# A change to a kernel

A Trainium2 kernel in raw Bass. Each change is traced through the code before it is run; then its result is given, and at the end why.

## The inputs

From the reference program:

~~~python
D_MODEL = 2048
BATCH = 1
SEQ = 256
DEPTH = 2
CHUNK = 64
N_A = DEPTH // 2
N_B = DEPTH - N_A
CONV_WIDTH = 31
SB_HEADS = 16
SB_HEAD_DIM = D_MODEL // SB_HEADS
Q_BLOCK = 128
PEER_HEADS = 8
N_KEYS = 128
N_EXPERTS = N_KEYS * N_KEYS
PEER_TOPK = 16
D_QUERY = 256
D_QHALF = D_QUERY // 2
TOKEN_BLOCK = 128
ALPHA = (2.0 * DEPTH) ** 0.25
DEEPNORM_BETA = (8.0 * DEPTH) ** -0.25
LN_EPS = 1e-5
kernel_name = "yoco_conformer_stickbreaking_peer"
_drawn_inputs = setup_inputs
def setup_inputs(seed: int = 0) -> dict:
    key = jax.random.key(seed)
    ks = jax.random.split(key, 20)
    D = D_MODEL
    f32 = jnp.float32
    nrm = lambda k, shape, scale: jax.random.normal(k, shape, f32) * scale
    return {
        "x": jax.random.normal(ks[0], (BATCH, SEQ, D), f32),
        "conv_w_in": nrm(ks[1], (N_A, D, 2 * D), D ** -0.5),
        "conv_b_in": nrm(ks[2], (N_A, 2 * D), 0.02),
        "conv_w_dw": nrm(ks[3], (N_A, CONV_WIDTH, 1, D), CONV_WIDTH ** -0.5),
        "conv_b_dw": nrm(ks[4], (N_A, D), 0.02),
        "conv_ln_g": 1.0 + nrm(ks[5], (N_A, D), 0.02),
        "conv_ln_b": nrm(ks[6], (N_A, D), 0.02),
        "conv_w_out": nrm(ks[7], (N_A, D, D), D ** -0.5 * DEEPNORM_BETA),
        "conv_b_out": nrm(ks[8], (N_A, D), 0.02),
        "attn_w_kv": jnp.concatenate([
            nrm(ks[9], (D, D), D ** -0.5),
            nrm(ks[10], (D, D), D ** -0.5 * DEEPNORM_BETA)], axis=1),
        "attn_w_q": nrm(ks[11], (N_B, D, D), D ** -0.5),
        "attn_w_o": nrm(ks[12], (N_B, D, D), D ** -0.5 * DEEPNORM_BETA),
        "peer_w_q": nrm(ks[13], (DEPTH, D, PEER_HEADS * D_QUERY), D ** -0.5),
        "peer_sub_keys": nrm(ks[14], (DEPTH, PEER_HEADS, 2, N_KEYS, D_QHALF), D_QHALF ** -0.5),
        "peer_u": nrm(ks[15], (DEPTH, N_EXPERTS, D), D ** -0.5),
        "peer_v": nrm(ks[16], (DEPTH, N_EXPERTS, D), DEEPNORM_BETA),
        "ln_g": 1.0 + nrm(ks[17], (DEPTH, 2, D), 0.02),
        "ln_b": nrm(ks[18], (DEPTH, 2, D), 0.02),
    }
def setup_inputs(seed=0):
    import zlib
    import numpy as np
    out = dict(_drawn_inputs(seed))
    spreads = {}
    factors = {}
    for name, (base, spread) in spreads.items():
        noise = np.random.default_rng([zlib.crc32(name.encode()), seed]).standard_normal(out[name].shape)
        drawn = base * np.exp(spread * noise) if base else spread * noise
        out[name] = __import__('jax').numpy.asarray(drawn.astype(out[name].dtype))
    for name, factor in factors.items():
        out[name] = (out[name] * factor).astype(out[name].dtype)
    return out
~~~

## The kernel

This version passes the check below. Parts that the changes do not touch are left out, as marked.

~~~python
from contextlib import ExitStack
import concourse.bass as bass
from concourse import mybir
F32 = mybir.dt.float32
F32R = mybir.dt.float32r
U32 = mybir.dt.uint32
F8 = mybir.dt.float8e4
ALU = mybir.AluOpType
ACT = mybir.ActivationFunctionType
AX_X = mybir.AxisListType.X
P = 128
LN_EPS = 1e-5
TOPK = 16
RING = 4
U_RING = 8
TURNED = (0, 4)
G_RING = 6
D_RING = 4
BATCH = 4
SETS = 4
PAIR = 2
FIRST_ADDS = 32
OPEN_GATHERS = 48
# ... lines 24 to 36 stand in the diff
PILOT = 4
CH_GROUPS = ((0, 1), (1, 4), (4, 8), (8, 12), (12, 16))
def build(nc, x, conv_w_in, conv_b_in, conv_w_dw, conv_b_dw, conv_ln_g, conv_ln_b, conv_w_out, conv_b_out,
          attn_w_kv, attn_w_q, attn_w_o, peer_w_q, peer_sub_keys, peer_u, peer_v, ln_g, ln_b, out):
    _, S, D = x.shape
    KC = D // P
    TB = S // P
    W = conv_w_dw.shape[1]
    PAD = W - 1
    HEADS = D // P
    LAYERS, PH, _, NKEY, DQ = peer_sub_keys.shape
    HC = PH * 2
    NEXP = peer_u.shape[1]
    SLOTS = PH * TOPK
    GROUPS = SLOTS // U_RING
    RING_GROUPS = TB * GROUPS - 1
    DOTTED = [s for s in range(U_RING) if s not in TURNED]
    NT, ND = len(TURNED), len(DOTTED)
    HALF = D // 2
    TILES = TB * SLOTS
# ... lines 57 to 63 left out
    def route_steps(kind, heads):
        return {"keys": 10 * heads, "pairs": 1 + 5 * heads, "part": PART_STEPS, "logits": 1, "gate": 3}[kind]
# ... lines 66 to 68 left out
    def part_done(tb, first):
        return route_at("part", tb, first) + PART_STEPS
    ROUTE_STEPS = sum(route_steps(r[0], r[3] - r[2]) for r in ROUTING)
    Q = D // 512
    PANELS = 8
    assert TB == 2 and KC == 16 and Q == 4 and NKEY == P and DQ == P and HC == KC and EARLY == U_RING
    P_OUT, P_WQ = 2 * PANELS, [3 * PANELS, 8 * PANELS]
    P_K, P_V, P_Q, P_O = 4 * PANELS, 5 * PANELS, 6 * PANELS, 7 * PANELS
    HALVES = 2 * PANELS
    CHUNK_STEPS = W + 2
    def first_half(n):
        return 2 * (n - P_OUT)
    IN_HALVES = 2 * P_OUT
    U_OUT, U_WQ = first_half(P_OUT), [first_half(n) for n in P_WQ]
    U_K, U_V, U_Q, U_O = first_half(P_K), first_half(P_V), first_half(P_Q), first_half(P_O)
    TOKEN_MAJOR = (range(U_OUT, U_OUT + HALVES), range(U_V, U_V + HALVES), range(U_O, U_O + HALVES))
    with ExitStack() as ctx:
        def sb(name, shape, dt=F32):
            return ctx.enter_context(nc.sbuf_tensor(name, shape, dt))
        def sem(name):
            return ctx.enter_context(nc.semaphore(name))
        ps = ctx.enter_context(nc.psum_tensor("ps", [P, 8, 512], F32))
        x_tok = sb("x_tok", [P, TB, D])
        ln_rows_at = nc.sbuf_base
        ln_rows = sb("ln_rows", [P, 2, D])
# ... lines 94 to 96 left out
        ring = sb("ring", [P, RING, 2 * D])
        work_at = nc.sbuf_base
        work = sb("work", [P, 20480])
# ... lines 100 to 130 left out
        w_hi = nc.alloc_sbuf_tensor_at("w_hi", [P, 2, D], F32R, offset=ring_at + 4 * 2 * 2 * D)
        w_lo = nc.alloc_sbuf_tensor_at("w_lo", [P, 2, D], F32R, offset=ring_at + 4 * 3 * 2 * D)
# ... lines 133 to 143 left out
        def view(at, *shape):
# ... lines 145 to 147 left out
            v = work[:, at:at + n]
# ... lines 149 to 165 left out
        bias_row = view(11300, D)
# ... lines 167 to 172 left out
        score = view(4096, 2, TB, HC // 2 * NKEY)
        pair_s = view(17408, 2, TOPK * TOPK)
        u_chan = view(18432, 2, KC // 2, P)
        mean_ones = view(19500, P)
        pilot_ones = view(19700, P)
        iota_i = view(19900, P).bitcast(mybir.dt.int32)
        hot = view(16384, SLOTS // 2, TOPK)
        sk_raw = view(16384, HC, P)
        sk_t = view(8192, HC, P)
        k_t = view(0, HEADS, S)
        v_tok = view(4096, TB, D)
        q_t = view(8192, HEADS, S)
        AW = S + P
        att = view(16384, 5, AW)
        soft = view(16384 + 5 * AW, 3, AW)
        consts = sem("consts")
        x_loaded = [sem(f"x_loaded{i}") for i in range(TB)]
        first_part = [[sem(f"first_part{i}{j}") for j in range(4)] for i in range(RING // 2)]
# ... lines 191 to 196 stand in the diff
        g_row = [sem(f"g_row{i}") for i in range(G_RING)]
        v_all = [sem(f"v_all{i}") for i in range(D_RING)]
        v_last = [sem(f"v_last{i}") for i in range(D_RING)]
        vec_t, vec_taken = sem("vec_t"), sem("vec_taken")
        xt_ready, xt_taken = sem("xt_ready"), sem("xt_taken")
        first_sum = sem("first_sum")
        bank_sum = sem("bank_sum")
        x_split = sem("x_split")
        conv_split, o_split = sem("conv_split"), sem("o_split")
        w_rounded, w_split = sem("w_rounded"), sem("w_split")
        w_hi_used = sem("w_hi_used")
        proj = sem("proj")
        chunk_taken = sem("chunk_taken")
        sig_ready = sem("sig_ready")
        bank_claimed = sem("bank_claimed")
        x_biased, res_placed = sem("x_biased"), sem("res_placed")
        glu_done = sem("glu_done")
        conv_steps = sem("conv_steps")
        ch_stat, ch_steps, ch_act = sem("ch_stat"), sem("ch_steps"), sem("ch_act")
        shifted, squared = sem("shifted"), sem("squared")
        ln_steps = [sem(f"ln_steps{i}") for i in range(4)]
# ... lines 218 to 233 left out
        hot_made, hot_ready = sem("hot_made"), sem("hot_ready")
        set_made, set_weighed, set_weighed_pool = sem("set_made"), sem("set_weighed"), sem("set_weighed_pool")
        set_used = sem("set_used")
        open_diag = sem("open_diag")
        stored_made = sem("stored_made")
        iota_copied = sem("iota_copied")
        numbers_ready, numbers_taken = sem("numbers_ready"), sem("numbers_taken")
        mix_ready, mix_taken = sem("mix_ready"), sem("mix_taken")
        x_scaled, dense_sum = sem("x_scaled"), sem("dense_sum")
        act_tick = sem("act_tick")
        v_taken = sem("v_taken")
        z_ready, rest_ready, o_ready = sem("z_ready"), sem("rest_ready"), sem("o_ready")
        z_abs, z_soft, z_logit, att_masked = sem("z_abs"), sem("z_soft"), sem("z_logit"), sem("att_masked")
        z_copied, z_log, att_exp, o_copied = sem("z_copied"), sem("z_log"), sem("att_exp"), sem("o_copied")
        u_tab = peer_u.rearrange("l e d -> (l e) d")
        v_tab = peer_v.rearrange("l e (c d) -> (l e c) d", c=2)
        def panel_chan(slot):
# ... lines 251 to 262 stand in the diff
        def half_as(buf, u):
            v = buf[:, u % 2, :]
            return v if any(u in r for r in TOKEN_MAJOR) else v.rearrange("p (c n) -> p c n", c=KC)
        def buffer_free(u):
            return max(IN_HALVES, IN_HALVES + u - 1)
# ... lines 268 to 275 stand in the diff
            return score[:, m // (HC // 2), :, m % (HC // 2) * NKEY:(m % (HC // 2) + 1) * NKEY]
        def ring_group(layer, tb):
            return layer * RING_GROUPS + tb * GROUPS - 1
        def row_at(layer, tb):
            return (ring_group(layer, tb) + 1) * 16
        def turned_banks(h):
            return ps[:, Q + 2 * h:Q + 2 * h + 2, :].rearrange("p a (b c) -> p (a b) c", c=P)
        def add_tile(k):
            if k < 4:
                return work[:, 16384 + k * HALF:16384 + (k + 1) * HALF]
            return more_add[:, k - 4, :]
        def early_banks(n):
            return Q // 2 if n % 2 else 0
        def norm_at(n, tb):
            return (LN_STEPS - early_banks(n)) * tb
        def row_done(n, tb, q):
            return norm_at(n, tb) + LN_HEAD - early_banks(n) + q + 1
        def last_row(k):
            if k < 2:
                return last_v[:, k, :]
            return work[:, (k - 2) * HALF:(k - 1) * HALF]
        def last_weight(j):
            return work[:, 2 * HALF + j * P:2 * HALF + (j + 1) * P]
# ... lines 299 to 314 left out
        def _(sp):
            for tb in range(TB):
                sp.dma_start(x_tok[:, tb, :], x[0, tb * P:(tb + 1) * P, :]).then_inc(x_loaded[tb], 16)
            def by_columns(w):
                return w.rearrange("(c p) n -> p c n", p=P)
            def load_chan(w, n, col):
                sp.dma_start(panel_chan(n % RING), by_columns(w)[:, :, col:col + 256]).then_inc(panel[n % RING], 16)
            def load_rows(n):
                if n and n % 2 == 0:
                    sp.wait_ge(ln_steps[n - 1], norm_at(n - 1, TB))
                for i, w in enumerate((ln_g, ln_b)):
                    sp.dma_start(ln_rows[:, i, :], w[n // 2, n % 2:n % 2 + 1, :].partition_broadcast(P)) \
                      .then_inc(rows_loaded, 16)
            def load_keys(layer):
                sp.dma_start(sk_raw, peer_sub_keys[layer].rearrange("h c k d -> k (h c) d")).then_inc(sk_loaded, 16)
            w_in = conv_w_in[0]
            for n in range(RING // 2):
                for j in range(4):
                    rows = slice(4 * j, 4 * j + 4)
                    sp.dma_start(panel_chan(n)[:, rows, :], by_columns(w_in)[:, rows, n * D:n * D + 256]).then_inc(first_part[n][j], 16)
            sp.dma_start(vec_raw[0:NB_IN, :], conv_b_in.rearrange("l (r p) -> (l r) p", p=P)).then_inc(vec_loaded, 16)
            for i, w in enumerate((conv_b_dw, conv_ln_g, conv_ln_b)):
                at = NB_IN + i * KC
                sp.dma_start(vec_raw[at:at + KC, :], w.rearrange("l (r p) -> (l r) p", p=P)).then_inc(vec_loaded, 16)
            taps_by_row = conv_w_dw.rearrange("l w o (c p) -> (l w o c) p", p=P)
            RT = W * KC // 4
            sp.dma_start(taps_raw[0:RT, :, :], taps_by_row.rearrange("(r q) p -> q r p", q=RT)).then_inc(vec_loaded, 16)
            sp.dma_start(bias_row, conv_b_out[0:1, :].partition_broadcast(P)).then_inc(bias_loaded, 16)
            for n in range(RING // 2, RING):
                load_chan(w_in, n, (n % 2) * D + (n // 2) * 256)
            load_keys(0)
            with sp.Fori(1, 2 * PANELS // RING) as i:
                for s in range(RING):
                    sp.wait_ge(proj, 2 * RING * i + (2 * s - 2 * RING + (2 if s % 2 else 3)))
                    sp.dma_start(panel_chan(s), by_columns(w_in)[:, :, bass.ds(i * 512 + ((s % 2) * D + (s // 2) * 256), 256)]) \
                      .then_inc(panel[s], 16)
            def load_split(w, n, p, token_major=False, col=0):
                local = n - P_OUT
# ... lines 353 to 370 stand in the diff
                sp.wait_ge(early_used, EARLY * (layer + 1))
                for k in range(D_RING):
                    weighed = layer * ROUNDS * SETS // 2 + (k + 1) * (ROUNDS // D_RING) * SETS // 2
                    sp.wait_ge(set_weighed, weighed)
                    sp.wait_ge(set_weighed_pool, weighed)
                    sp.wait_ge(d_used, layer * NKEY + k + 1)
                    sp.dma_start(all_v[:, k, :], rows[k * P:(k + 1) * P, HALF:D]).then_inc(v_all[k], 16)
                with sp.Fori(1, full) as i:
                    for k in range(D_RING):
                        sp.wait_ge(d_used, i * D_RING + (layer * NKEY + k + 1))
                        sp.dma_start(all_v[:, k, :], rows[bass.ds(i * (D_RING * P) + k * P, P), HALF:D]).then_inc(v_all[k], 16)
                sp.wait_ge(mix_taken, 2 + BATCHES * TB * (layer + 1))
                for k in range(D_RING):
                    if k == 2:
                        sp.wait_ge(d_used, D_RING + layer * NKEY + 2 * HALF // P)
                    row = full * D_RING + k
                    sp.dma_start(last_row(k), rows[row * P:(row + 1) * P, HALF:D]).then_inc(v_last[k], 16)
                sp.wait_ge(d_used, D_RING + layer * NKEY + full * D_RING)
                load_rows(2 * layer + 1)
            load_v(0)
            sp.wait_ge(g_used, G_RING + ADDS - 1)
            for p in range(PANELS):
                load_split(attn_w_kv, P_K + p, p)
            load_rows(2)
            for p in range(PANELS):
                load_split(attn_w_kv, P_V + p, p, True, D)
            for p in range(PANELS):
                load_split(attn_w_q[0], P_Q + p, p)
            for p in range(PANELS):
                load_split(attn_w_o[0], P_O + p, p, True)
# ... lines 401 to 408 stand in the diff
                    sp.wait_ge(ln_steps[3], row_done(3, tb, 2 * half + 1))
                    cols = slice(half * (D // 2), (half + 1) * (D // 2))
                    sp.dma_start(out[0, tb * P:(tb + 1) * P, cols], x_tok[:, tb, cols]).then_inc(stored, 16)
            sp.wait_ge(stored, 16 * TB * 2)
        @block.gpsimd
        def _(pool):
            pool.memset(ones[:, :], 1.0).then_inc(consts, 1)
            pool.memset(mean_ones, 1.0 / D).then_inc(consts, 1)
            pool.memset(pilot_ones, 1.0 / (PILOT * P)).then_inc(consts, 1)
            pool.iota(iota_i, pattern=[[1, P]], base=0, channel_multiplier=0).then_inc(consts, 1)
            pool.wait_ge(consts, 4)
            pool.affine_select(ident[:, :], ones[:, :], pattern=[[-1, P]], base=0, channel_multiplier=1,
                               compare_op=ALU.is_equal, fill=0.0).then_inc(consts, 1)
            pool.affine_select(tri[:, :], ones[:, :], pattern=[[-1, P]], base=0, channel_multiplier=1,
                               compare_op=ALU.is_ge, fill=0.0).then_inc(consts, 1)
            pool.affine_select(causal[:, :], ones[:, :], pattern=[[1, P]], base=0, channel_multiplier=-1,
                               compare_op=ALU.is_gt, fill=0.0).then_inc(consts, 1)
            pool.tensor_copy(iota_f[:, :], iota_i).then_inc(consts, 1)
            pool.wait_ge(consts, 8)
            pool.tensor_scalar(alpha_ident[:, :], ident[:, :], ALPHA, None, ALU.mult).then_inc(consts, 1)
            def split_half(u):
# ... lines 430 to 432 left out
                for q in range(Q):
                    part = slice(q * 512, (q + 1) * 512) if whole else (slice(None), slice(q * Q, (q + 1) * Q))
                    last = pool.tensor_tensor(out=half_as(w_lo, u)[:, part] if whole else half_as(w_lo, u)[:, part[1], :],
                                              in0=raw_half(u)[:, part] if whole else raw_half(u)[:, part[1], :],
                                              in1=(half_as(w_hi, u)[:, part] if whole else half_as(w_hi, u)[:, part[1], :]).bitcast(F32),
                                              op=ALU.subtract)
                last.then_inc(w_split, 1)
            for layer in range(LAYERS):
                pool.wait_ge(w_split, U_WQ[layer])
# ... lines 442 to 455 left out
                def gather_group(tb, group, half, i=None):
                    n = ring_group(layer, tb) + group
                    copies = layer * (RING_GROUPS - 1 + V_COPIES) + tb * GROUPS + group - 1
                    slot = group * U_RING
                    if i is None:
                        copy_numbers(half, tb, slice(slot, slot + U_RING), copies)
                    else:
                        copy_numbers(half, tb, bass.ds(i * (2 * U_RING) + slot, U_RING), i * 2 + copies)
                    for s in range(U_RING):
                        gather_tile(half, s, n * (2 * NT) if i is None else i * (4 * NT) + n * (2 * NT),
                                    n * ND if i is None else i * (2 * ND) + n * ND)
                def gather_row(tile, slot, landed_in):
                    pool.indirect_dma_start(
                        tile, None, u_tab, bass.IndirectOffsetOnAxis(ap=index[:, 0, slot:slot + 1], axis=0)).then_inc(landed_in, 16)
                def gather_early(first, last):
                    for e in range(first, last):
                        if e >= ROOMS:
                            pool.wait_ge(early_used, layer * EARLY + e - ROOMS + 1)
                        gather_row(early_tile(e), e, early_row[e % ROOMS])
                def gather_first(first, last):
                    for s in range(first, last):
                        gather_row(u_tile(s), U_RING + s, u_row[s])
                def next_half(u):
                    pool.wait_ge(w_split, U_WQ[layer] + u)
                    split_half(U_WQ[layer] + u)
# ... lines 481 to 498 stand in the diff
                    gather_group(0, group, group % 2)
                for tb, first, group, pairs in ((0, 2, 4, 2), (0, 4, 8, 4), (1, 0, 0, 4), (1, 4, 8, 4)):
                    pool.wait_ge(route[layer], part_done(tb, first))
                    with pool.Fori(0, pairs) as i:
                        for half in range(2):
                            gather_group(tb, group + half, half, i)
                per = G_RING // TB
                opened = OPEN_GATHERS // G_RING
                copied = layer * (RING_GROUPS - 1 + V_COPIES) + RING_GROUPS - 1 - opened
                def gather_add(n):
                    pool.wait_ge(g_used, layer * ADDS + n + 1)
                    pool.indirect_dma_start(
                        add_tile(n % G_RING), None, v_tab,
                        bass.IndirectOffsetOnAxis(ap=index_v[:, n % TB, n // TB:n // TB + 1], axis=0)).then_inc(g_row[n % G_RING], 16)
                for n in range(G_RING):
                    if n == 2:
                        pool.wait_ge(h_steps, 2 + 2 * NT * RING_GROUPS * (layer + 1))
# ... lines 516 to 545 left out
                if layer == 0:
                    pool.wait_ge(d_used, D_RING + NKEY)
                    pool.wait_ge(w_split, U_K)
# ... lines 549 to 551 left out
        def _(pe):
            for n in range(RING // 2):
                pe.sem_inc(panel[n], 16)
# ... lines 555 to 558 left out
            def turn_x(n):
                for tb in range(TB):
                    if n == 0:
                        pe.wait_ge(x_loaded[tb], 16)
                    for j in range(KC // 4):
                        if n:
                            pe.wait_ge(ln_steps[n - 1], row_done(n - 1, tb, j))
# ... lines 566 to 577 left out
            def multiply_chan_by_pass(i, u, n):
# ... lines 579 to 583 left out
                pe.wait_ge(w_split, i * 8 + (u + 1))
# ... lines 585 to 591 left out
            def split_chan(u0, taken0, n):
                with pe.Fori(0, HALVES // 8) as i:
                    for j in range(8):
                        pe.wait_ge(w_split if j else w_rounded, i * 8 + (u0 + j + 1))
# ... lines 596 to 600 left out
            def split_tok(u0, hi, lo, ready, add, bank_free=None, taken=(), low_last=False):
# ... lines 602 to 614 left out
                def multiply_low_last(k, tb):
                    products = list(passes(k, u0 + k, hi, lo, None, slice(tb * P, (tb + 1) * P)))
                    for t, (w, xx) in enumerate(products):
                        if t == 2 and tb == 0:
                            pe.wait_ge(w_split, u0 + k + 1)
# ... lines 620 to 623 left out
                for k in range(KC):
# ... lines 625 to 630 left out
                    pe.wait_ge(w_split, u0 + k + 1)
# ... lines 632 to 650 left out
            def hidden_bank(i, bank, opening=False):
                pe.wait_ge(glu_done, i * 4 + (bank + 1))
                for kind in range(2):
                    panel_now = 2 * (bank // 2) + kind
                    if bank % 2 == 0 and not opening:
                        pe.wait_ge(panel[panel_now], i * 16 + 16)
                    for k in range(KC):
# ... lines 658 to 660 left out
                        mm = pe.matmul(ps[:, bank, kind * S:(kind + 1) * S],
                                       panel_chan(panel_now)[:, k, (bank % 2) * P:(bank % 2 + 1) * P],
# ... lines 663 to 709 left out
            split_tok(U_OUT, x_hi, conv_lo, lambda k: pe.wait_ge(conv_split, k + 1), True, None, (), True)
            def peer(layer):
# ... lines 712 to 728 left out
                def query_product(m, k, w, xx, start=False, stop=False):
                    return pe.matmul(ps[:, m % 8, 0:S], half_as(w, U_WQ[layer] + m)[:, k, :], xx[:, k, :], start=start, stop=stop,
                                     skip_group_check=True)
                def first_query_half():
                    pe.wait_ge(w_rounded, U_WQ[layer] + 1)
# ... lines 734 to 738 left out
                    pe.wait_ge(w_split, U_WQ[layer] + 1)
# ... lines 740 to 747 left out
                def query_half(m):
                    pe.wait_ge(w_rounded, U_WQ[layer] + m + 1)
# ... lines 750 to 758 left out
                    pe.wait_ge(w_split, U_WQ[layer] + m + 1)
# ... lines 760 to 765 left out
                for m in range(2, HALVES):
# ... lines 767 to 891 left out
            def open_o(k, bank):
                pe.wait_ge(w_split, U_O + k + 1)
# ... lines 894 to 896 left out
            for t in range(-2, HEADS + 3):
                if t + 2 < HEADS:
                    h = t + 2
                    pe.wait_ge(v_taken, Q + h + 1 if h < 2 else 8)
                    pe.wait_ge(w_split, U_Q + h + 1)
# ... lines 902 to 958 left out
        def _(act):
            act.sem_inc(chunk_taken, 8)
            act.sem_inc(mix_taken, 2)
            act.sem_inc(u_taken, 2)
            act.sem_inc(score_taken, 8)
            def take_x(n, tb):
                for j in range(Q):
                    b = Q * tb + j
                    act.wait_ge(xt_ready, 8 * n + b + 1)
                    to = x_hi if n else x_chan
                    act.activation(to[:, 4 * j:4 * j + 4, tb * P:(tb + 1) * P],
                                   ps[:, b, :].rearrange("p (a b) -> p a b", a=4), ACT.Copy).then_inc(xt_taken, 1)
            def norm(n, tb):
                if tb == 0:
                    act.preload_act_table(ACT.Sqrt)
                v = lnv[:, tb, :]
                act.wait_ge(ln_steps[n], norm_at(n, tb) + 6 - early_banks(n))
                act.activation(v[:, 1:2], v[:, 0:1], ACT.Sqrt).then_inc(ln_act[n], 1)
# ... lines 977 to 983 stand in the diff
            def exp_of(layer, tb):
                act.wait_ge(route[layer], route_at("logits", tb, 0) + 1)
                act.activation(logits[:, :, :], logits[:, :, :], ACT.Exp).then_inc(route_exp, 1)
            take_x(0, 0)
            take_x(0, 1)
            act.wait_ge(vec_t, 1)
            act.activation(vec[:, :], ps[:, 6, 0:NB_IN + 3 * KC], ACT.Copy).then_inc(vec_taken, 1)
            act.wait_ge(vec_t, 2)
            act.activation(taps[:, :], ps[:, 7, 0:W * KC], ACT.Copy).then_inc(vec_taken, 1)
            act.wait_ge(vec_taken, 2)
            def gate_bias(at):
                return vec[:, bass.ds(at, 1)] if not isinstance(at, int) else vec[:, at:at + 1]
            def gate_of(i, b):
                act.wait_ge(proj, i * 8 + (2 * b + 2))
                act.sem_inc(act_tick, 1)
                act.wait_ge(glu_done, i * 4 + (b + 3))
                act.sem_inc(act_tick, 1)
# ... lines 1001 to 1024 left out
            for u in range(2):
                round_half(U_OUT + u)
# ... lines 1027 to 1041 left out
            for u in range(2, HALVES):
                round_half(U_OUT + u)
                if u + 2 < KC:
                    swish(u + 2)
            def peer(layer):
                norm(2 * layer, 0)
                for u in range(2):
                    round_half(U_WQ[layer] + u)
# ... lines 1050 to 1062 left out
                def round_query_half(m):
                    act.wait_ge(w_hi_used, HALVES * layer + m - 1)
                    act.wait_ge(w_split, U_WQ[layer] + m - 1)
                    round_half(U_WQ[layer] + m, False)
                for m in range(HALVES):
                    if m and m % 2 == 0:
                        take_scores(m // 2 - 1)
                    if m + 2 < HALVES:
                        round_query_half(m + 2)
                    act.wait_ge(proj, 2 * P_WQ[layer] + m + 1)
# ... lines 1073 to 1083 left out
                def gelu_of(tb):
                    done = ring_group(layer, tb) + GROUPS
                    act.wait_ge(early_used, EARLY * (layer + 1))
# ... lines 1087 to 1119 left out
                act.wait_ge(early_used, EARLY * (layer + 1))
# ... lines 1121 to 1151 left out
                def open_diagonal(i):
                    if i >= 4:
                        act.wait_ge(g_used, G_RING + layer * ADDS + 2 * (i - 4) + 1)
                    elif layer:
# ... lines 1156 to 1183 left out
                for j in range(LAST // TB):
                    slot = (TILES - LAST + TB * j + 1) // TB
                    act.activation(last_weight(j), ident[:, :], ACT.Copy, scale=coef[:, 1, slot:slot + 1]).then_inc(last_diag, 1)
# ... lines 1187 to 1195 left out
            for u in range(U_K + 2, U_Q + 2):
# ... lines 1197 to 1201 left out
                elif c == U_Q - 1:
# ... lines 1203 to 1235 left out
            for u in range(2, HALVES):
# ... lines 1237 to 1239 left out
        def _(dve):
# ... lines 1241 to 1256 left out
            def gated(i, b, to):
                dve.wait_ge(sig_ready, i * 4 + (b + 1))
                dve.scalar_tensor_tensor(out=to, in0=ps[:, b, 0:S], scalar=column(i * 4 + b),
# ... lines 1260 to 1309 left out
            def split_half(u):
                dve.wait_ge(w_rounded, u + 1)
                dve.wait_ge(proj, buffer_free(u))
                dve.tensor_tensor(out=half_as(w_lo, u), in0=raw_half(u), in1=half_as(w_hi, u).bitcast(F32),
                                  op=ALU.subtract).then_inc(w_split, 1)
# ... lines 1315 to 1318 left out
            dve.wait_ge(w_rounded, U_OUT + 1)
            dve.wait_ge(proj, buffer_free(U_OUT))
            split_part(U_OUT, 0)
# ... lines 1322 to 1350 left out
            split_part(U_OUT, 1).then_inc(w_split, 1)
            divide(1)
            split_half(U_OUT + 1)
# ... lines 1354 to 1358 left out
            split_half(U_OUT + 2)
            centre(3)
            divide(3)
            split_half(U_OUT + 3)
# ... lines 1363 to 1365 left out
            split_half(U_OUT + 4)
            conv_low(5)
            for u in range(5, HALVES):
                split_half(U_OUT + u)
                if u + 1 < KC:
                    conv_low(u + 1)
            def norm(n, tb, wait_bank):
                taken = early_banks(n)
                at = norm_at(n, tb) - taken
                for q in range(Q - taken):
                    wait_bank(q)
                    dve.bn_stats(stats[:, tb, q, :], ps[:, Q * tb + q, :]).then_inc(ln_steps[n], 1)
                if taken:
                    dve.wait_ge(dense_stats, (n // 2) * TB * taken + (tb + 1) * taken)
                dve.wait_ge(ln_steps[n], at + 4)
                dve.bn_aggr(mv[:, tb, :], stats[:, tb, :, :]).then_inc(ln_steps[n], 1)
                dve.wait_ge(ln_steps[n], at + 5)
                dve.tensor_scalar(lnv[:, tb, 0:1], mv[:, tb, 1:2], LN_EPS, None, ALU.add).then_inc(ln_steps[n], 1)
                dve.wait_ge(rows_loaded, 32 * (n + 1))
                for c in range(2):
                    cols = slice(c * HALF, (c + 1) * HALF)
                    of = ps[:, Q * tb + 2 * c:Q * tb + 2 * c + 2, :].rearrange("p a b -> p (a b)")
                    dve.scalar_tensor_tensor(out=of, in0=of, scalar=mv[:, tb, 0:1], in1=ln_rows[:, 0, cols],
                                             op0=ALU.subtract, op1=ALU.mult).then_inc(ln_steps[n], 1)
                dve.wait_ge(ln_act[n], tb + 1)
                dve.reciprocal(lnv[:, tb, 2:3], lnv[:, tb, 1:2]).then_inc(ln_steps[n], 1)
                dve.wait_ge(ln_steps[n], at + LN_HEAD)
                for q in range(Q):
                    cols = slice(q * 512, (q + 1) * 512)
                    dve.scalar_tensor_tensor(out=x_tok[:, tb, cols], in0=ps[:, Q * tb + q, :], scalar=lnv[:, tb, 2:3],
                                             in1=ln_rows[:, 1, cols], op0=ALU.mult, op1=ALU.add).then_inc(ln_steps[n], 1)
# ... lines 1397 to 1412 left out
            def route_keys(layer, tb, first, last):
                dve.wait_ge(score_taken, 8 + HC * layer + 2 * last)
                top16(lambda r: key_s[:, tb, 2 * first + r, :], lambda r: key_i[:, tb, 2 * first + r, :],
                      lambda r: scores_of(2 * first + r)[:, tb, :], 2 * (last - first), route_at("keys", tb, first), route[layer])
            def route_pairs(layer, tb, first, last):
                done = route[layer]
                at = route_at("pairs", tb, first)
                n = last - first
                keys = key_s[:, tb, 2 * first:2 * last, :].rearrange("p (h c) k -> p h c k", c=2)
                dve.tensor_tensor(out=pair_s[:, 0:n, :].rearrange("p t (a b) -> p t a b", a=TOPK),
                                  in0=keys[:, :, 0, :].unsqueeze(3).to_broadcast([P, n, TOPK, TOPK]),
                                  in1=keys[:, :, 1, :].unsqueeze(2).to_broadcast([P, n, TOPK, TOPK]),
                                  op=ALU.add).then_inc(done, 1)
                dve.wait_ge(done, at + 1)
                top16(lambda r: best_s[:, tb, first + r, :], lambda r: best_j[:, tb, first + r, :], lambda r: pair_s[:, r, :], n, at + 1, done)
            def part_numbers(layer, tb, first, last):
                done = route[layer]
                at = route_at("part", tb, first)
# ... lines 1431 to 1439 left out
            def part_key(layer, tb, first, last, c):
                done = route[layer]
                at = route_at("part", tb, first) + 5 + 3 * c
                n = last - first
                slots = slice(first * TOPK, last * TOPK)
                keys = key_f[:, 2 * first:2 * last, :].rearrange("p (h c) k -> p h c k", c=2)
# ... lines 1446 to 1450 left out
                dve.tensor_tensor(out=hot_hk, in0=hot_hk, in1=keys[:, :, c, :].unsqueeze(2).to_broadcast([P, n, TOPK, TOPK]),
# ... lines 1452 to 1455 left out
            def part_index(layer, tb, first, last):
                done = route[layer]
                at = route_at("part", tb, first) + 11
# ... lines 1459 to 1478 left out
            def x_low(n, tb):
                for j in range(Q):
                    b = Q * tb + j
                    dve.wait_ge(xt_taken, 8 * n + b + 1)
                    part = (slice(None), slice(4 * j, 4 * j + 4), slice(tb * P, (tb + 1) * P))
                    dve.tensor_tensor(out=x_lo[part], in0=ps[:, b, :].rearrange("p (a b) -> p a b", a=4),
                                      in1=x_hi[part].bitcast(F32), op=ALU.subtract).then_inc(x_split, 1)
            def peer(layer):
                def sublayer_sum(tb, q):
                    if q < Q - 1:
                        dve.wait_ge(bank_sum, ((Q - 1) * TB) * 2 * layer + (Q - 1) * tb + q + 1)
                    elif tb == 0:
                        dve.wait_ge(first_sum, 2 * layer + 1)
                    else:
                        dve.wait_ge(proj, 2 * P_WQ[layer])
                def mixer_sum(tb, q):
                    if q == 0 and tb == 0:
                        dve.wait_ge(g_used, G_RING + (layer + 1) * ADDS)
                    elif q == 0:
# ... lines 1498 to 1502 left out
                def dot(tb, tile, landed_in, landed_at, slot):
                    dve.wait_ge(landed_in, landed_at)
                    dve.scalar_tensor_tensor(out=tile, in0=tile, scalar=1.0, in1=x_tok[:, tb, :],
                                             op0=ALU.mult, op1=ALU.mult, accum_out=coef[:, tb, slot]).then_inc(u_used, 1)
                def take_dot(tb, e, steps, slot):
                    dve.wait_ge(h_steps, steps)
                    block = ps[:, 2 + e, 0:P]
                    dve.scalar_tensor_tensor(out=block, in0=block, scalar=1.0, in1=ident[:, :],
                                             op0=ALU.mult, op1=ALU.mult, accum_out=coef[:, tb, slot]).then_inc(h_taken, 1)
                def early_dots(first, last):
                    for e in range(first, last):
                        tile = early_tile(e)
                        dve.wait_ge(early_row[e % ROOMS], early_landed(layer, e))
                        dve.scalar_tensor_tensor(out=tile, in0=tile, scalar=1.0, in1=x_tok[:, 0, :],
                                                 op0=ALU.mult, op1=ALU.mult, accum_out=coef[:, 0, e:e + 1]).then_inc(early_used, 1)
# ... lines 1518 to 1526 left out
                def half_group(tb, group, half):
                    base = ring_group(layer, tb)
                    for s in range(half * U_RING // 2, (half + 1) * U_RING // 2):
                        if s in TURNED:
                            e = TURNED.index(s)
                            slot = (group - 1) * U_RING + s
                            take_dot(tb, e, 2 * ((base + group - 1) * NT + e) + 4, slice(slot, slot + 1))
                        else:
                            slot = group * U_RING + s
                            dot(tb, u_tile(s), u_row[s], group * 16 + row_at(layer, tb), slice(slot, slot + 1))
# ... lines 1537 to 1553 left out
                def add(landed_in, tile, tb, n, slot):
                    dve.wait_ge(landed_in, n[0])
                    dve.wait_ge(g_used, n[1])
                    dve.scalar_tensor_tensor(out=add_sum(tb), in0=tile, scalar=coef[:, tb, slot], in1=add_sum(tb),
# ... lines 1558 to 1571 left out
                        dve.wait_ge(set_used, layer * ROUNDS * SETS + n + 2)
                        dve.tensor_tensor(out=hot_set[:, m:m + 2, 1, :, :],
                                          in0=ps[:, 7, 0:P].unsqueeze(1).unsqueeze(1).to_broadcast([P, 2, PAIR, P]),
                                          in1=by_slot[:, 1, 1, t:t + 2 * PAIR].rearrange("p (a b) -> p a b", a=2).unsqueeze(3).to_broadcast([P, 2, PAIR, P]),
                                          op=ALU.is_equal).then_inc(set_made, 1)
                def stored_masks(first, last):
                    for b in range(first, min(last, BATCHES)):
                        dve.tensor_tensor(out=hot_8[:, b * BATCH:(b + 1) * BATCH, :], in0=iota_f[:, :].unsqueeze(1).to_broadcast([P, BATCH, P]),
                                          in1=by_slot[:, 1, 0, b * BATCH:(b + 1) * BATCH].unsqueeze(2).to_broadcast([P, BATCH, P]),
                                          op=ALU.is_equal, saturate=False).then_inc(stored_made, 1)
                def next_half(u):
                    dve.wait_ge(w_split, U_WQ[layer] + u)
                    split_half(U_WQ[layer] + u)
                for h in range(2):
                    route_keys(layer, 0, h, h + 1)
                    route_pairs(layer, 0, h, h + 1)
                part_numbers(layer, 0, 0, 2)
                for c in range(2):
# ... lines 1590 to 1606 stand in the diff
                part_index(layer, 0, 2, 4)
                early_dots(7, EARLY)
                first_dots(0, U_RING // 2)
                route_keys(layer, 0, 6, 8)
                first_dots(U_RING // 2, U_RING)
                route_pairs(layer, 0, 6, 8)
                dots(0, 2, 3)
                gate_logits(layer, 0)
                part_numbers(layer, 0, 4, 8)
                part_key(layer, 0, 4, 8, 0)
                dots(0, 3, 4)
                part_key(layer, 0, 4, 8, 1)
                part_index(layer, 0, 4, 8)
                dots(0, 4, 5)
# ... lines 1621 to 1627 stand in the diff
                part_numbers(layer, 1, 0, 4)
                part_key(layer, 1, 0, 4, 0)
                dots(0, GROUPS - 2, GROUPS - 1)
                part_key(layer, 1, 0, 4, 1)
                part_index(layer, 1, 0, 4)
                gate_logits(layer, 1)
                dots(0, GROUPS - 1, GROUPS)
                part_numbers(layer, 1, 4, 8)
                part_key(layer, 1, 4, 8, 0)
                opening_dots()
                part_key(layer, 1, 4, 8, 1)
                part_index(layer, 1, 4, 8)
                gates(layer, 1)
                weights(0)
                dots(1, 1, 2)
                dve.wait_ge(numbers_taken, layer * TB + 1)
                for p in range(BATCHES // 2):
                    masks(2 * p)
# ... lines 1646 to 1706 left out
            dve.wait_ge(w_split, U_K + 2)
# ... lines 1708 to 1747 left out
            for u in range(2, HALVES):
                split_half(U_O + u)
            peer(1)
_INS = ["x", "conv_w_in", "conv_b_in", "conv_w_dw", "conv_b_dw", "conv_ln_g", "conv_ln_b", "conv_w_out", "conv_b_out",
        "attn_w_kv", "attn_w_q", "attn_w_o", "peer_w_q", "peer_sub_keys", "peer_u", "peer_v", "ln_g", "ln_b"]
# ... lines 1753 to 1766 left out
~~~

## The check

Each version is built for the chip and then run in the instruction-level simulator with its race detector on. The run must end, and the outputs must be finite and agree with the reference within bounds. A version can fail by a data race, a semaphore race, a deadlock, NaN or inf, wrong values, a read of memory that it has not written, or a refusal by the build. The simulator fills memory that was never written with NaN and refuses most reads of bytes that still belong to an earlier tile.

## Change 1, to the kernel above

~~~diff
--- before.py
+++ after.py
@@ -24,13 +24,15 @@
 LAST = 6
 DOUBLE = 2
 EARLY = 8
-ROOMS = 4
+ROOMS = 2
+QUERY_SLOT = (0, 1, 2, 0, 1, 0, 1, 2)
+QUERY_ORDER = (0, 1, 2, 3, 4, 7, 5, 6)
 LN_STEPS = 13
 LN_HEAD = 9
 ROUTING = (("keys", 0, 0, 1), ("pairs", 0, 0, 1), ("keys", 0, 1, 2), ("pairs", 0, 1, 2), ("part", 0, 0, 2),
-           ("keys", 0, 2, 4), ("pairs", 0, 2, 4), ("keys", 0, 4, 6), ("pairs", 0, 4, 6), ("part", 0, 2, 4),
+           ("keys", 1, 0, 2), ("keys", 0, 2, 4), ("pairs", 0, 2, 4), ("keys", 0, 4, 6), ("pairs", 0, 4, 6), ("part", 0, 2, 4),
            ("keys", 0, 6, 8), ("pairs", 0, 6, 8), ("logits", 0, 0, 8), ("part", 0, 4, 8), ("gate", 0, 0, 8),
-           ("keys", 1, 0, 2), ("pairs", 1, 0, 2), ("keys", 1, 2, 4), ("pairs", 1, 2, 4),
+           ("pairs", 1, 0, 2), ("keys", 1, 2, 4), ("pairs", 1, 2, 4),
            ("keys", 1, 4, 6), ("pairs", 1, 4, 6), ("keys", 1, 6, 8), ("pairs", 1, 6, 8),
            ("part", 1, 0, 4), ("logits", 1, 0, 8), ("part", 1, 4, 8), ("gate", 1, 0, 8))
 PART_STEPS = 14
@@ -191,6 +193,7 @@
         vec_loaded, bias_loaded = sem("vec_loaded"), sem("bias_loaded")
         rows_loaded, sk_loaded, stored = sem("rows_loaded"), sem("sk_loaded"), sem("stored")
         panel = [sem(f"panel{i}") for i in range(RING)]
+        row_panel = sem("row_panel")
         u_row = [sem(f"u_row{i}") for i in range(U_RING)]
         early_row = [sem(f"early_row{i}") for i in range(ROOMS)]
         early_used = sem("early_used")
@@ -251,12 +254,21 @@
             return ring[:, slot, :].rearrange("p (c n) -> p c n", c=KC)
         def panel_tok(slot):
             return ring[:, slot, :].rearrange("p (c n) -> p c n", c=2)
+        def slot_of(n):
+            for first in P_WQ:
+                if first <= n < first + PANELS:
+                    return QUERY_SLOT[n - first]
+            return (n - P_OUT) % 2
+        def earlier_in_slot(n):
+            return [m for m in range(P_OUT, n) if slot_of(m) == slot_of(n)]
         def landed(n):
-            if n < P_OUT:
-                return n // RING + 1
-            return P_OUT // RING + (n - P_OUT) // 2 + 1
+            return len(earlier_in_slot(n)) + 1 + (0 if slot_of(n) == 2 else P_OUT // RING)
+        def panel_landed(n):
+            return row_panel if slot_of(n) == 2 else panel[slot_of(n)]
         def raw_half(u):
-            slot, m = (u // 2) % 2, u % 2
+            slot, m = slot_of(P_OUT + (u - U_OUT) // 2), u % 2
+            if slot == 2:
+                return ln_rows[:, :, :].rearrange("p a b -> p (a b)").rearrange("p (c n) -> p c n", c=KC)[:, :, m * P:(m + 1) * P]
             if any(u in r for r in TOKEN_MAJOR):
                 return panel_tok(slot)[:, m, :]
             return panel_chan(slot)[:, :, m * P:(m + 1) * P]
@@ -268,8 +280,8 @@
         def u_tile(s):
             return ring[:, s // 2, (s % 2) * D:(s % 2 + 1) * D]
         def early_tile(e):
-            k = e % ROOMS
-            return ln_rows[:, k, :] if k < 2 else work[:, 10240:10240 + D] if k == 2 else work[:, 18432:18432 + D]
+            at = (10240, 18432)[e % ROOMS]
+            return work[:, at:at + D]
         def early_landed(layer, e):
             return (layer * (EARLY // ROOMS) + e // ROOMS + 1) * 16
         def scores_of(m):
@@ -353,18 +365,24 @@
                 if local < 2:
                     sp.wait_ge(proj, IN_HALVES - 5 + local)
                 elif n >= P_K + 2 or n < P_K:
-                    sp.wait_ge(w_split, 2 * (local - 1))
+                    sp.wait_ge(w_split, 2 * (earlier_in_slot(n)[-1] - P_OUT + 1) if earlier_in_slot(n) else 2)
                 if token_major:
-                    to, src = panel_tok(local % 2), by_columns(w)[:, 2 * p:2 * p + 2, col:col + D]
+                    to, src = panel_tok(slot_of(n)), by_columns(w)[:, 2 * p:2 * p + 2, col:col + D]
+                elif slot_of(n) == 2:
+                    to, src = ln_rows[:, :, :].rearrange("p a b -> p (a b)").rearrange("p (c n) -> p c n", c=KC), by_columns(w)[:, :, p * 256:p * 256 + 256]
                 else:
-                    to, src = panel_chan(local % 2), by_columns(w)[:, :, p * 256:p * 256 + 256]
-                sp.dma_start(to, src).then_inc(panel[local % 2], 16)
+                    to, src = panel_chan(slot_of(n)), by_columns(w)[:, :, p * 256:p * 256 + 256]
+                sp.dma_start(to, src).then_inc(panel_landed(n), 16)
+            def load_query(layer):
+                for p in QUERY_ORDER:
+                    if p == 2:
+                        sp.wait_ge(ln_steps[2 * layer], norm_at(2 * layer, TB))
+                    load_split(peer_w_q[layer], P_WQ[layer] + p, p)
             for p in range(PANELS):
                 load_split(conv_w_out[0], P_OUT + p, p, True)
                 if p == 1:
                     load_rows(0)
-            for p in range(PANELS):
-                load_split(peer_w_q[0], P_WQ[0] + p, p)
+            load_query(0)
             def load_v(layer):
                 rows = peer_v[layer]
                 full = NKEY // D_RING - 1
@@ -401,8 +419,7 @@
                 if p == 2:
                     sp.wait_ge(o_split, HEADS)
                     load_keys(1)
-            for p in range(PANELS):
-                load_split(peer_w_q[1], P_WQ[1] + p, p)
+            load_query(1)
             load_v(1)
             for tb in range(TB):
                 for half in range(2):
@@ -481,18 +498,17 @@
                 for u in range(8):
                     split_half(U_WQ[layer] + u)
                 pool.wait_ge(route[layer], part_done(0, 0))
-                gather_early(0, 3)
+                gather_early(0, 2)
                 next_half(9)
-                gather_early(3, 5)
+                gather_early(2, 4)
                 next_half(11)
-                gather_early(5, 7)
+                gather_early(4, 5)
+                gather_first(0, 2)
                 next_half(13)
-                gather_early(7, EARLY)
-                pool.wait_ge(w_split, U_WQ[layer] + HALVES - 2)
-                gather_first(0, 2)
+                gather_early(5, 6)
+                gather_first(2, 4)
                 next_half(HALVES - 1)
-                pool.wait_ge(w_split, U_WQ[layer] + HALVES)
-                gather_first(2, 4)
+                gather_early(6, EARLY)
                 pool.wait_ge(proj, 2 * (P_WQ[layer] + PANELS))
                 gather_first(4, U_RING)
                 for group in (2, 3):
@@ -977,7 +993,7 @@
             def round_half(u, whole_half_used=True):
                 if u % 2 == 0:
                     n = P_OUT + u // 2
-                    act.wait_ge(panel[n % 2], 16 * landed(n))
+                    act.wait_ge(panel_landed(n), 16 * landed(n))
                 if whole_half_used:
                     act.wait_ge(proj, buffer_free(u))
                 act.activation(half_as(w_hi, u), raw_half(u), ACT.Copy).then_inc(w_rounded, 1)
@@ -1590,17 +1606,20 @@
                     part_key(layer, 0, 0, 2, c)
                 part_index(layer, 0, 0, 2)
                 next_half(8)
-                early_dots(0, 2)
+                route_keys(layer, 1, 0, 2)
+                early_dots(0, 1)
+                next_half(10)
+                early_dots(1, 2)
                 route_keys(layer, 0, 2, 4)
-                next_half(10)
-                route_pairs(layer, 0, 2, 4)
                 early_dots(2, 3)
                 next_half(12)
+                route_pairs(layer, 0, 2, 4)
                 early_dots(3, 5)
+                next_half(14)
                 route_keys(layer, 0, 4, 6)
-                next_half(14)
+                early_dots(5, 6)
                 route_pairs(layer, 0, 4, 6)
-                early_dots(5, 7)
+                early_dots(6, 7)
                 part_numbers(layer, 0, 2, 4)
                 for c in range(2):
                     part_key(layer, 0, 2, 4, c)
@@ -1621,7 +1640,8 @@
                 dots(0, 5, 6)
                 gates(layer, 0)
                 for n in range(PH // 2):
-                    route_keys(layer, 1, 2 * n, 2 * n + 2)
+                    if n:
+                        route_keys(layer, 1, 2 * n, 2 * n + 2)
                     dots(0, 6 + 2 * n, 7 + 2 * n)
                     route_pairs(layer, 1, 2 * n, 2 * n + 2)
                     dots(0, 7 + 2 * n, 8 + 2 * n)
~~~

### Trace

1. The hunks, in order.
   - Constants: `ROOMS` 4→2, new `QUERY_SLOT` and `QUERY_ORDER`; `("keys", 1, 0, 2)` moves up in `ROUTING`.
   - New semaphore `row_panel`.
   - `slot_of`, `earlier_in_slot`, `landed`, `panel_landed`, `raw_half`: query panels 2 and 7 live in `ln_rows`.
   - `early_tile`: work columns 10240 and 18432 only.
   - `load_split` and `load_query`: new waits, targets and order, for both layers.
   - Pool: gathers are rearranged, and two `w_split` waits before `gather_first` disappear.
   - ACT `round_half`: waits on `panel_landed(n)`.
   - DVE: tb 1 keys of heads 0-1 move early; halves and early dots are re-interleaved; the later loop skips n = 0.

2. Slots and counts. `P_OUT`=16, `P_WQ`=[24, 64], `P_K`=32. Layer 0 gives slot 0 = 24, 27, 29; slot 1 = 25, 28, 30; slot 2 = 26, 31. Load order 24, 25, 26, 27, 28, 31, 29, 30 is increasing inside each slot, so `landed` counts correctly. `landed(16)` = 0+1+4 = 5, as before. For n=32, slot 0 has seven earlier loads (16, 18, 20, 22, 24, 27, 29), so 12. `landed(26)`=1 and `landed(31)`=2 on `row_panel`; layer 1 gives 3 and 4.

3. Does each load wait for the old reader?
   - n=24: last earlier 22, `w_split` ≥ 14.
   - n=25: 16. n=27: 2*(24-16+1)=18. n=28: 20. n=31: 22. n=29: 24. n=30: 26.
   - n=34: 34, as before. n=64: 94. n=65: 96. n=66: 32 plus the norm wait.
   
   Halves are split in u order, since `next_half` waits for `w_split` ≥ `U_WQ + u`. Each split follows its rounding through `w_rounded`, so both raw readers are covered.

4. `ln_rows` as a panel. It holds 2*2048 = 4096 fp32 and the panel needs 16*256 = 4096, so the shape fits. Norm 2*layer reads the rows; `load_query` waits for `norm_at(…, 2)` = 26. Steps per tb are 4+1+1+2+1+4 = 13, so 26 covers every reader. Norm itself waits `rows_loaded`, so the row DMAs have landed. `load_rows(2*layer+1)` comes after the last `d_used` wait in `load_v`, past the query products. The norm needs no query panel that SP loads after this wait, so SP's wait closes no cycle.

5. Early rooms. e=2 waits `early_used` ≥ 1, e=3 ≥ 2, e=4 ≥ 3, e=7 ≥ 6, each the dot of tile e-2. `early_landed` for e=7 is (layer*4+3+1)*16, and each of the two semaphores gets four gathers per layer. Both address ranges were rooms before. `pair_s` ends at 17408+512 = 17920, below 18432.

6. Moved keys. `route_keys(layer, 1, 0, 2)` waits `score_taken` ≥ 8+16*layer+4, which covers keys 0..3. `scores_of` spans both token blocks and tb 1 has its own `key_s` rows. DVE order is part(0,0,2), keys(1,0,2), keys(0,2,4), pairs, keys(0,4,6), pairs, part(0,2,4), as in the new `ROUTING`. Later n=0 does only pairs(1,0,2), also as listed. Tick counts agree.

7. Deadlock? Pool gathers 0-1 with no wait, then half 9 after DVE half 8. DVE half 10 needs half 9. Gathers 2 and 3 need dots 0 and 1. Pool half 11 needs DVE half 10; DVE half 12 needs Pool half 11, and dot 2 needs only gather 2. Gather 4 needs dot 2. Pool half 13 needs DVE half 12. Gather 5 needs dot 3, which needs gather 3. DVE half 14 needs Pool half 13, which precedes gather 5. Pool half 15 needs DVE half 14; gathers 6 and 7 need dots 4 and 5. No cycle appears.

8. `gather_first(0, 2)` writes `u_tile(0)` and `u_tile(1)`, which are `ring[:, 0, 0:2D]`, all of slot 0. The last query panel there is 29, halves 10 and 11. Half 10 is split by DVE, and Pool's `next_half(11)` waits for it. ACT's rounding of half 11 precedes Pool's split through `w_rounded`. That leaves Pool's split of half 11, which reads `raw_half(u)`, columns 128:256 of each of the 16 chunks in ring slot 0.

9. Is that read finished before the gather's DMA writes? Between them stands only `gather_early(4, 5)`, whose wait is `early_used` ≥ layer*8+3, the dot of tile 2. On DVE that dot precedes `next_half(12)`, the first DVE instruction to need half 11. So `early_used` = 3 can be reached with half 11 unsplit. The score waits before it reach only keys 0..7 and do not need half 11. The new code has no wait for `w_split` ≥ `U_WQ`+12 before the gather.

10. Could Pool's queue order close it? The Trainium skill's GPSIMD page says consecutive Pool instructions are not a barrier between Q7 cores: completion gates only those that wait on the semaphore. Its DMA page says a pair of Q7 cores generates SWDGE descriptors. The pages therefore give no order between cores 2-7 subtracting partitions 32-127 and the gather. Nothing in them rules out that a gathered row overwrites raw weights still to be read. The old code had `pool.wait_ge(w_split, U_WQ[layer] + HALVES - 2)` right after Pool's own half 13. Since `next_half(13)` already waited for 13, that wait added exactly completion of Pool's own split. It was removed.

11. `gather_first(2, 4)` writes ring slot 1, where panel 30 holds halves 12 and 13. Pool splits 13 just before. The intervening `gather_early(5, 6)` waits for `early_used` ≥ 4, the dot of tile 3, which on DVE follows half 12 but precedes half 14. Half 13's completion is again not implied. The old `w_split` ≥ `U_WQ`+16 wait is gone too.

12. `gather_first(4, 8)` covers `w_hi` and `w_lo` and still waits `proj` for all query halves, whose products need every split. That one is ordered.

13. Weighing: panel counts, `ln_rows` reuse, routing and progress hold. The fault met first is Pool's read of half 11 against the indirect DMA into ring slot 0, repeated for half 13 and slot 1. It is an unordered read/write pair on every schedule, though values may come out right if the DMA starts late. The remaining doubt is whether the detector counts a Pool compute read as finished when the same queue issues a DMA. The forecast is a data race.

Verdict before the run: it fails with a data race (chance of passing: 33 in 100).

### Result

The version failed with a data race.

~~~text
RaceCondition: Single-core race (core 0)
WRITE(ring) without proper synchronization with prior op READ(ring) which is Pool instruction #55, but this WRITE is only synchronized with Pool instructions through #52. The current op is SDMA packets on SWDGE queue 0 (qPoolDynamic) engines 0,1,2,3,4,5,6,7,8,9,10,11,12,13,14,15 (#5 on engine 0).
Prior Instruction I-511 :  PL TensorTensor wait:S[proj]>=58 out=[dt.float32r@w_lo_56_set+2048:[[4096, 128], [1, 512]]] in=[dt.float32@ring_set+128:[[16384, 128], [256, 4], [1, 128]], dt.float32@w_hi_55_set+2048:[[4096, 128], [1, 512]]] op=AluOpType.subtract 
Current Instruction I-521 :  PL DMACopy out=[dt.float32@ring_set:[[16384, 128], [1, 2048]]] in=[dt.float32@in_peer_u_set:[[2048, 32768], [1, 2048]], dt.uint32@index_set+8:[[256, 128], [1, 1]], R[Pool_last_index_519]] queue=qPoolDynamic mode=Copy oob_is_err=True cce_op=AluOpType.bypass single_packet=False ant_dge_precooked=False  update:S[u_row0]+=16
~~~

## Trying a fix

Step 9 found it. The read's `proj` >= 58 equals 32+27-1, so u=27 is query half 11 (16+11) in slot 0; the writer, updating `u_row0`, is `gather_first(0, 2)`. Completion needs `w_split` >= `U_WQ`+12; step 11's twin, half 13, needs +14.

~~~diff
--- before.py
+++ after.py
@@ -504,7 +504,9 @@
                 next_half(11)
                 gather_early(4, 5)
+                pool.wait_ge(w_split, U_WQ[layer] + 12)
                 gather_first(0, 2)
                 next_half(13)
                 gather_early(5, 6)
+                pool.wait_ge(w_split, U_WQ[layer] + 14)
                 gather_first(2, 4)
                 next_half(HALVES - 1)
~~~

Each wait makes Pool hold the gather until its own preceding split has completed, and earlier halves of that slot are counted too. Each next increment, half 12 or half 14, comes from a DVE split that already waits for the same count, so no semaphore race is added. No further DVE progress is needed, so no cycle arises. The risk left is a fault in the reused rooms or moved keys that this race hid. Chance of passing: 82 in 100.

The patched version passed the check.

The patched version passes, so the reported race is gone in the simulator; it was not run on a chip. Both waits went in together, so no run tested the second, for half 13, alone. The patch cures the fault: each gather now waits for the read it could overtake. It gives up only the overlap of these four gathers, two in each `gather_first` call, with Pool's own preceding split; the slots, the rooms and the moved keys stay.

## Why change 1 failed

The Trainium skill's GPSIMD page says that consecutive Pool instructions are no barrier between Q7 cores, and completion does not hold back the next one; the deciding rule is that to order a later one after the completion of a Pool compute read takes a wait that covers it, directly or through another engine's waits, or an explicit drain. Before the change, the `w_split` waits for `HALVES - 2` and `HALVES` supplied that order. The pages therefore leave open whether a chip could overwrite raw weights still being read (not run).

The trace in hindsight. The forecast was right. Steps 8 and 9 decided it: half 11 read from slot 0, and an `early_used` wait of 3 that half 11 need not precede.

Step 7 is false in "Pool gathers 0-1 with no wait": `pool.wait_ge(route[layer], part_done(0, 0))` stands before them. Step 10 is false in "right after Pool's own half 13": `gather_early(7, EARLY)` stood between.

Step 9's remark on scores leans on the unprinted body of `take_scores`.

The result settles step 13's doubt: the checker does not count a Pool read as finished when the same queue issues a DMA. Step 11's second fault, half 13 against slot 1, was not reported; the patched version guards it with the wait for `+ 14`.

To carry over. When a DMA issued from Pool writes a buffer that an earlier Pool instruction reads, check that a wait or an explicit drain before the DMA covers the completion of that read, a wait directly or through another engine's waits; here a wait for all earlier halves stops one short of it.
